# A change to a kernel

A Trainium2 kernel in Tile for eight cores. Each change is traced through the code before it is run; then its result is given, and at the end why.

## The inputs

From the reference program:

~~~python
D_MODEL = 1024
BATCH = 1
SEQ = 1024
DEPTH = 1
N_MIXERS = 2
EPS = 1e-6
GDN_QK_HEADS = 8
GDN_V_HEADS = 16
GDN_HEAD_DIM = 128
GDN_CONV = 4
GDN_CHUNK = 64
GDN_QK_W = GDN_QK_HEADS * GDN_HEAD_DIM
GDN_V_W = GDN_V_HEADS * GDN_HEAD_DIM
GDN_CONV_W = 2 * GDN_QK_W + GDN_V_W
GDN_IN = GDN_CONV_W + GDN_V_W + 2 * GDN_V_HEADS
NSA_HEADS = 16
NSA_GROUPS = 4
NSA_HPG = NSA_HEADS // NSA_GROUPS
NSA_HEAD_DIM = 64
NSA_CMP_LEN = 32
NSA_CMP_STRIDE = 16
NSA_SLC_LEN = 64
NSA_TOP_K = 8
NSA_WINDOW = 512
NSA_QBLOCK = 128
NSA_Q_W = NSA_HEADS * NSA_HEAD_DIM
NSA_KV_W = NSA_GROUPS * NSA_HEAD_DIM
NSA_IN = 2 * NSA_Q_W + 6 * NSA_KV_W + 3 * NSA_HEADS
REL_BUCKETS = 32
REL_MAX_DIST = 128
NEG_INF = -1e30
kernel_name = 'hybrid_gdn_nsa_adaln'
_drawn_inputs = setup_float32
def setup_float32(seed: int = 0) -> dict:
    key = jax.random.key(0)
    ks = jax.random.split(key, 20)
    n_a = (DEPTH + N_MIXERS - 1) // N_MIXERS
    n_b = DEPTH // N_MIXERS
    nrm = lambda k, shape, scale: jax.random.normal(k, shape, jnp.float32) * scale
    dt = jnp.exp(jax.random.uniform(ks[7], (n_a, GDN_V_HEADS), jnp.float32, math.log(1e-3), math.log(1e-1)))
    return {
        'x': nrm(ks[0], (BATCH, SEQ, D_MODEL), 1.0),
        'c': nrm(ks[1], (BATCH, D_MODEL), 1.0),
        'ada_w': nrm(ks[2], (DEPTH, D_MODEL, 3 * D_MODEL), D_MODEL ** -0.5),
        'ada_b': nrm(ks[3], (DEPTH, 3 * D_MODEL), 0.01),
        'norm_g': 1.0 + nrm(ks[4], (DEPTH, D_MODEL), 0.05),
        'gdn_w_in': nrm(ks[5], (n_a, D_MODEL, GDN_IN), D_MODEL ** -0.5),
        'gdn_conv_w': nrm(ks[6], (n_a, GDN_CONV, GDN_CONV_W), GDN_CONV ** -0.5),
        'gdn_a_log': jnp.log(jax.random.uniform(ks[8], (n_a, GDN_V_HEADS), jnp.float32, 1.0, 16.0)),
        'gdn_dt_bias': dt + jnp.log(-jnp.expm1(-dt)),
        'gdn_norm_w': 1.0 + nrm(ks[9], (n_a, GDN_HEAD_DIM), 0.05),
        'gdn_w_out': nrm(ks[10], (n_a, GDN_V_W, D_MODEL), GDN_V_W ** -0.5),
        'nsa_w_in': nrm(ks[11], (n_b, D_MODEL, NSA_IN), D_MODEL ** -0.5),
        'nsa_cmp_pos': nrm(ks[12], (n_b, 2, NSA_CMP_LEN, NSA_HEAD_DIM), 0.1),
        'nsa_cmp_w1': nrm(ks[13], (n_b, 2, NSA_CMP_LEN * NSA_HEAD_DIM, NSA_HEAD_DIM), (NSA_CMP_LEN * NSA_HEAD_DIM) ** -0.5),
        'nsa_cmp_w2': nrm(ks[14], (n_b, 2, NSA_HEAD_DIM, NSA_HEAD_DIM), NSA_HEAD_DIM ** -0.5),
        'nsa_w_out': nrm(ks[15], (n_b, NSA_Q_W, D_MODEL), NSA_Q_W ** -0.5),
        'rel_bias': nrm(ks[16], (REL_BUCKETS, NSA_HEADS), 0.5),
        'final_g': 1.0 + nrm(ks[17], (D_MODEL,), 0.05),
    }
def setup_float32(seed=0):
    import zlib
    import numpy as np
    out = dict(_drawn_inputs(seed))
    spreads = {}
    factors = {'ada_b': 5.087}
    for name, (base, spread) in spreads.items():
        noise = np.random.default_rng([zlib.crc32(name.encode()), seed]).standard_normal(out[name].shape)
        drawn = base * np.exp(spread * noise) if base else spread * noise
        out[name] = jnp.asarray(drawn.astype(out[name].dtype))
    for name, factor in factors.items():
        out[name] = (out[name] * factor).astype(out[name].dtype)
    return out
def setup_inputs():
    return {k: jnp.asarray(v).astype(jnp.bfloat16) for k, v in setup_float32(0).items()}
~~~

## The kernel

This version passes the check below.

~~~python
import concourse.bass as bass
import concourse.tile as tile
from concourse import mybir
from concourse.kernels.custom_comms.mesh import tile_mesh_allgather_device, tile_mesh_alltoall_device
BF = mybir.dt.bfloat16
F16 = mybir.dt.float16
F = mybir.dt.float32
ALU = mybir.AluOpType
AF = mybir.ActivationFunctionType
CORES = ("core_a", "core_b", "hbm")
GROUPS = [list(range(8))]
PIECES = [(0, 256), (256, 256), (512, 256), (768, 256)]
NQ = 4
EPS = 1e-6
def input_shard_spec():
    return {"ada_w": (None, None, CORES), "ada_b": (None, CORES)}
def kernel(tc, ins, outs):
    nc = tc.nc
    V, A, P, T = nc.vector, nc.scalar, nc.gpsimd, nc.tensor
    PE = []
    off = 0
    for s, n in PIECES:
        PE.append((s, n, n // 8, off))
        off += n // 8
    with (
        tc.sbuf_pool(name="const", bufs=1) as cp,
        tc.sbuf_pool(name="work", bufs=2) as wp,
        tc.psum_pool(name="ps", bufs=2) as pp,
        tc.psum_pool(name="ps1", bufs=1) as p1,
    ):
        def run(*gens):
            gens = [g_ if isinstance(g_, tuple) else (g_, 1) for g_ in gens]
            while gens:
                for item in list(gens):
                    for _ in range(item[1]):
                        if next(item[0], 0) == 0:
                            gens.remove(item)
                            break
        def chain(*gens):
            for g_ in gens:
                yield from g_
        def mmt(name="mm"):
            return pp.tile([128, 512], F, name=name, tag="mm")
        def gt(name="g"):
            return p1.tile([128, 512], F, name=name, tag="g")
        misc = p1.tile([128, 512], F, name="misc")
        def sct(w, n):
            if w == "B":
                return misc[:, 0:256]
            return p1.tile([128, n], F, name="sc" + w, tag="sc" + w)
        def ivx():
            return misc[:, 256:512]
        def tpt(name="tp"):
            return tpm
        tpm = p1.tile([128, 1024], BF, name="tpm")
        def ivt(q):
            return p1.tile([128, 512], F, name="iv", tag=f"iv{q % 2}")
        x = ins["x"][0]
        st = cp.tile([19, 128], BF, name="st")
        st2 = cp.tile([25, 128], BF, name="st2")
        ada = cp.tile([128, 8, 384], BF, name="ada")
        nc.scalar.dma_start(out=ada[:], in_=ins["ada_w"][0].rearrange("(k p) c -> p k c", p=128))
        pid = nc.sync.partition_id()
        nc.scalar.dma_start(out=st[0:8, :], in_=ins["c"][0].rearrange("(k p) -> k p", p=128))
        nc.scalar.dma_start(out=st[16:19, :], in_=ins["ada_b"][0].rearrange("(k p) -> k p", p=128))
        nc.scalar.dma_start(out=st[8:16, :], in_=ins["norm_g"][0].rearrange("(k p) -> k p", p=128))
        xs = cp.tile([128, 1024], BF, name="xs")
        for (s, n, tk, o) in PE:
            nc.sync.dma_start(out=xs[o:o + tk, :], in_=x[bass.ds(pid * tk + s, tk), :])
        W = cp.tile([128, 8, 772], BF, name="W")
        win = ins["gdn_w_in"][0].rearrange("(k p) c -> p k c", p=128)
        cw = ins["gdn_conv_w"][0]
        nc.sync.dma_start(out=W[:, :, 128:256], in_=win[:, :, bass.ds(pid * 128 + 1024, 128)])
        nc.sync.dma_start(out=W[:, :, 0:128], in_=win[:, :, bass.ds(pid * 128, 128)])
        nc.sync.dma_start(out=st2[12:16, :], in_=cw[:, bass.ds(pid * 128 + 1024, 128)])
        nc.sync.dma_start(out=st2[8:12, :], in_=cw[:, bass.ds(pid * 128, 128)])
        nc.sync.dma_start(out=W[:, :, 256:512], in_=win[:, :, bass.ds(pid * 256 + 2048, 256)])
        nc.sync.dma_start(out=st2[16:20, :], in_=cw[:, bass.ds(pid * 256 + 2048, 128)])
        nc.sync.dma_start(out=st2[20:24, :], in_=cw[:, bass.ds(pid * 256 + 2176, 128)])
        nc.sync.dma_start(out=st2[24:25, :], in_=ins["gdn_norm_w"][:, :])
        nc.sync.dma_start(out=st2[0:8, :], in_=ins["final_g"][:].rearrange("(k p) -> k p", p=128))
        with nc.allow_non_contiguous_dma(reason="four columns"):
            nc.sync.dma_start(out=W[:, :, 768:770], in_=win[:, :, bass.ds(pid * 2 + 6144, 2)])
            nc.sync.dma_start(out=W[:, :, 770:772], in_=win[:, :, bass.ds(pid * 2 + 6160, 2)])
        al = cp.tile([128, 4], BF, name="al")
        nc.sync.dma_start(out=al[:, 0:2], in_=ins["gdn_a_log"][0:1, bass.ds(pid * 2, 2)].broadcast_to([128, 2]))
        nc.sync.dma_start(out=al[:, 2:4], in_=ins["gdn_dt_bias"][0:1, bass.ds(pid * 2, 2)].broadcast_to([128, 2]))
        nc.sync.dma_start(out=W[:, :, 512:768], in_=win[:, :, bass.ds(pid * 256 + 4096, 256)])
        WO = cp.tile([128, 16, 1024], BF, name="WO")
        wov = ins["gdn_w_out"][0].rearrange("(k p) c -> p k c", p=128)
        ident = cp.tile([128, 128], BF, name="ident")
        ones = cp.tile([128, 128], BF, name="ones")
        nones = cp.tile([128, 128], BF, name="nones")
        tri = cp.tile([128, 128], BF, name="tri")
        onesf = cp.tile([128, 128], F, name="onesf")
        trif = cp.tile([128, 128], F, name="trif")
        mQ = cp.tile([128, 4, 128], BF, name="mQ")
        mA = cp.tile([128, 4, 128], BF, name="mA")
        nhalf = cp.tile([128, 16], F, name="nhalf")
        V.memset(ones[:], 1.0)
        V.memset(nones[:], -1.0)
        V.memset(onesf[:], 1.0)
        V.memset(nhalf[:], -0.5)
        P.affine_select(out=ident[:], in_=ones[:], pattern=[[-1, 128]], base=0, channel_multiplier=1,
                        compare_op=ALU.is_equal, fill=0.0)
        P.affine_select(out=tri[:], in_=ones[:], pattern=[[1, 128]], base=0, channel_multiplier=-1,
                        compare_op=ALU.is_ge, fill=0.0)
        P.affine_select(out=trif[:], in_=onesf[:], pattern=[[1, 128]], base=0, channel_multiplier=-1,
                        compare_op=ALU.is_ge, fill=0.0)
        V.memset(mQ[:], 0.0)
        V.memset(mA[:], 0.0)
        P.affine_select(out=mQ[:], in_=mQ[:], pattern=[[0, 4], [1, 128]], base=0, channel_multiplier=-1,
                        compare_op=ALU.is_ge, fill=-1e30)
        P.affine_select(out=mA[:], in_=mA[:], pattern=[[0, 4], [-1, 128]], base=0, channel_multiplier=1,
                        compare_op=ALU.is_gt, fill=-1e30)
        id64 = cp.tile([128, 4, 64], F16, name="id64")
        masks = cp.tile([128, 3, 64], F16, name="masks")
        bms = []
        for w in (16, 32, 64):
            bm = wp.tile([128, 128 // w, w], BF, name=f"bm{w}", bufs=1)
            P.affine_select(out=bm[:], in_=ones[:].rearrange("p (a b) -> p a b", b=w), pattern=[[-w, 128 // w], [0, w]],
                            base=0, channel_multiplier=1, compare_op=ALU.is_ge, fill=0.0)
            P.affine_select(out=bm[:], in_=bm[:], pattern=[[w, 128 // w], [0, w]], base=w - 1,
                            channel_multiplier=-1, compare_op=ALU.is_ge, fill=0.0)
            bms.append(bm[:].rearrange("p a b -> p (a b)"))
        bs = wp.tile([128, 128], BF, name="bs", bufs=1)
        P.affine_select(out=bs[:], in_=bms[0], pattern=[[-1, 128]], base=0, channel_multiplier=1,
                        compare_op=ALU.is_gt, fill=0.0)
        V.tensor_tensor(out=id64[:, 0, :], in0=ident[:, 0:64], in1=ident[:, 64:128], op=ALU.add)
        V.tensor_copy(id64[:, 1:4, :], id64[:, 0:1, :].broadcast_to([128, 3, 64]))
        for i in range(3):
            V.tensor_tensor(out=masks[:, i, :], in0=bms[i][:, 0:64], in1=bms[i][:, 64:128], op=ALU.add)
        for i in (2, 1):
            V.tensor_tensor(out=masks[:, i, :], in0=masks[:, i, :], in1=masks[:, i - 1, :], op=ALU.subtract)
        V.tensor_tensor(out=masks[:, 0, :], in0=bs[:, 0:64], in1=bs[:, 64:128], op=ALU.add)
        sel = cp.tile([128, 4], F, name="sel")
        V.tensor_tensor(out=sel[:], in0=ident[:, 28:32], in1=ident[:, 60:64], op=ALU.add)
        for j in (2, 3):
            V.tensor_tensor(out=sel[:], in0=sel[:], in1=ident[:, 32 * j + 28:32 * j + 32], op=ALU.add)
        tp = tpt()
        T.transpose(tp[:, 0:19], st[:], ident[0:19, 0:19])
        cs = cp.tile([128, 19], F, name="cs")
        V.tensor_copy(cs[:], tp[:, 0:19])
        ct = cp.tile([128, 8], F, name="ct")
        A.activation(ct[:], cs[:, 0:8], AF.Tanh, scale=0.5)
        cond = cp.tile([128, 8], BF, name="cond")
        V.scalar_tensor_tensor(out=cond[:], in0=ct[:], scalar=1.0, in1=cs[:, 0:8], op0=ALU.add, op1=ALU.mult)
        pm = mmt("pm")
        for j in range(3):
            for k in range(8):
                T.matmul(pm[:, j:j + 1], ada[:, k, j * 128:(j + 1) * 128], cond[:, k:k + 1],
                         start=(k == 0), stop=(k == 7))
        modl = cp.tile([128, 3], F, name="modl")
        V.scalar_tensor_tensor(out=modl[:], in0=pm[:, 0:3], scalar=0.5, in1=cs[:, 16:19], op0=ALU.mult, op1=ALU.add)
        mod8 = cp.tile([128, 8, 3], F, name="mod8")
        tile_mesh_allgather_device(tc, mod8[:], modl[:], "R p f -> S p R f", replica_groups=GROUPS)
        sqj = wp.tile([128, 1024], BF, name="sqj", bufs=1)
        xss = cp.tile([128, 1], F, name="xss")
        A.activation(sqj[:], xs[:], AF.Square, accum_out=xss[:])
        xms = cp.tile([128, 1], F, name="xms")
        V.tensor_scalar(out=xms[:], in0=xss[:], scalar1=1.0 / 1024, scalar2=EPS, op0=ALU.mult, op1=ALU.add)
        xr = cp.tile([128, 1], F, name="xr")
        P.tensor_tensor(out=xr[:], in0=xms[:], in1=nhalf[:, 0:1], op=ALU.pow)
        xn = wp.tile([128, 1024], BF, name="xn", bufs=1)
        V.tensor_scalar(out=xn[:], in0=xs[:], scalar1=xr[:], scalar2=None, op0=ALU.mult)
        modf = mod8[:].rearrange("p r j -> p (r j)")
        gs = cp.tile([128, 8], F, name="gs")
        V.scalar_tensor_tensor(out=gs[:], in0=modf[:, 8:16], scalar=1.0, in1=cs[:, 8:16], op0=ALU.add, op1=ALU.mult)
        xl = [cp.tile([128, 8, 32], BF, name=f"xl{q}") for q in range(NQ)]
        tp = tpt()
        for k in range(8):
            T.transpose(tp[:, k * 128:(k + 1) * 128], xn[:, k * 128:(k + 1) * 128], ident[:])
        pwm = mmt("pwm")
        for i in range(12):
            T.matmul(pwm[:], xn[:, 0:128], xn[:, 0:512], start=True, stop=True)
        tpq = tp[:].rearrange("p (k q t) -> p q k t", k=8, q=4)
        for q in range(NQ):
            xm = wp.tile([128, 8, 32], F, name="xm")
            V.tensor_tensor(out=xm[:], in0=tpq[:, q], in1=gs[:].unsqueeze(2).broadcast_to([128, 8, 32]), op=ALU.mult)
            V.tensor_tensor(out=xl[q][:], in0=xm[:], in1=modf[:, 0:8].unsqueeze(2).broadcast_to([128, 8, 32]), op=ALU.add)
        evall = cp.tile([128, NQ, 2048], BF, name="evall")
        ev = [evall[:, q, :].rearrange("p (r k t) -> p r k t", r=8, k=8) for q in range(NQ)]
        with tc.collective(replica_groups=GROUPS, shared_outs=[evall[:, q, :] for q in range(NQ)], sems=NQ) as cc:
            for q in range(NQ):
                cc.remote_dma_broadcast_einops(evall[:, q, :].rearrange("p (r f) -> p r f", r=8),
                                               xl[q][:].rearrange("p k t -> p (k t)"),
                                               remote_sem=cc.sems[q], repeat="R p f -> S p R f")
            for q in range(NQ):
                cc.wait_inc(cc.sems[q], 16, acquire=[evall[:, q, :]])
        for g in range(4):
            V.tensor_copy(WO[0:1, g * 4, 0:1], ev[NQ - 1][0:1, 0, 0, 0:1])
            nc.sync.dma_start(out=WO[:, g * 4:g * 4 + 4, :], in_=wov[:, g * 4:g * 4 + 4, :])
        tp = tpt()
        T.transpose(tp[:, 0:25], st2[:], ident[0:25, 0:25])
        cs2 = cp.tile([128, 25], F, name="cs2")
        V.tensor_copy(cs2[:], tp[:, 0:25])
        cd = cp.tile([128, 16, 128], BF, name="cd")
        for i in range(16):
            V.tensor_scalar(out=cd[:, i, :], in0=ident[:], scalar1=cs2[:, 8 + i:9 + i], scalar2=None, op0=ALU.mult)
        nw = cp.tile([128, 1], F, name="nw")
        V.tensor_scalar(out=nw[:], in0=cs2[:, 24:25], scalar1=0.5, scalar2=None, op0=ALU.mult)
        xT = cp.tile([128, 8, 128], BF, name="xT")
        tp = tpt()
        for k in range(8):
            T.transpose(tp[:, k * 128:(k + 1) * 128], xs[:, k * 128:(k + 1) * 128], ident[:])
        A.copy(xT[:].rearrange("p k i -> p (k i)"), tp[:])
        halo = [None]
        qkv = cp.tile([128, 4, 1024], BF, name="qkv")
        zs = cp.tile([128, 2, 1024], BF, name="zs")
        Ub, T64b = [], []
        for i in range(NQ):
            u = cp.tile([128, 4, 128], F16, name=f"U{i}")
            P.memset(u[:], 0.0)
            Ub.append(u)
            u = cp.tile([64, 4, 64], F16, name=f"T64{i}")
            P.memset(u[:], 0.0)
            T64b.append(u)
        S = []
        for h in range(2):
            s0 = wp.tile([128, 128], BF, name=f"S{h}", tag=f"S{h}", bufs=3)
            V.memset(s0[:], 0.0)
            S.append(s0)
        def proj(q):
            t0 = q * 256
            pre = wp.tile([128, 4, 259], BF, name="pre")
            if q == 0:
                V.memset(pre[:, :, 0:3], 0.0)
            else:
                V.tensor_copy(pre[:, :, 0:3], halo[0][:, :, 256:259])
            halo[0] = pre
            def mm_w(ps, t):
                for k in range(8):
                    T.matmul(ps[:, t % 2 * 256:(t % 2 + 1) * 256], W[:, k, t * 128:(t + 1) * 128], ev[q][:, :, k, :],
                             start=(k == 0), stop=(k == 7))
            def conv(pc, t):
                for w in range(4):
                    T.matmul(pc[:, t % 2 * 256:(t % 2 + 1) * 256], cd[:, t * 4 + w, :], pre[:, t, w:w + 256],
                             start=(w == 0), stop=(w == 3))
            def tanh(ps):
                th = wp.tile([128, 512], BF, name="th")
                A.activation(th[:], ps[:], AF.Tanh, scale=0.5)
                return th
            def gate2(th, ps, dst):
                V.scalar_tensor_tensor(out=dst, in0=th[:].rearrange("p (t n) -> p t n", t=2), scalar=1.0,
                                       in1=ps[:].rearrange("p (t n) -> p t n", t=2), op0=ALU.add, op1=ALU.mult)
            for tp2 in range(2):
                ps = mmt("pj")
                mm_w(ps, tp2 * 2)
                yield 1
                mm_w(ps, tp2 * 2 + 1)
                A.copy(pre[:, tp2 * 2:tp2 * 2 + 2, 3:259], ps[:].rearrange("p (t n) -> p t n", t=2))
                yield 1
            pc0 = mmt("pc")
            conv(pc0, 0)
            conv(pc0, 1)
            th0 = tanh(pc0)
            yield 1
            pc1 = mmt("pc")
            conv(pc1, 2)
            conv(pc1, 3)
            gate2(th0, pc0, qkv[:, 0:2, t0:t0 + 256])
            th1 = tanh(pc1)
            yield 1
            gate2(th1, pc1, qkv[:, 2:4, t0:t0 + 256])
            pz = mmt("pz")
            mm_w(pz, 4)
            yield 1
            mm_w(pz, 5)
            thz = tanh(pz)
            yield 1
            gate2(thz, pz, zs[:, :, t0:t0 + 256])
            yield 1
        def sm(name, dt=F):
            return cp.tile([128, 8, 2], dt, name=name)
        def bc2(ap):
            return ap.unsqueeze(1).broadcast_to([128, 8, 2])
        beta, xa, ax, ex, lx, g = sm("beta"), sm("xa"), sm("ax"), sm("ex"), sm("lx"), sm("g")
        eg, ed, egt = sm("eg"), sm("ed"), sm("egt")
        ba = cp.tile([128, 8, 4], F, name="ba")
        ea = cp.tile([128, 2], F, name="ea")
        dtb = cp.tile([128, 2], F, name="dtb")
        gc = cp.tile([128, 16], F, name="gc")
        fl = lambda t: t[:].rearrange("p n h -> p (n h)")
        TGs = [cp.tile([128, 4, 128], F16, name=f"TG{q}") for q in range(NQ)]
        A.activation(ea[:], al[:, 0:2], AF.Exp)
        V.tensor_copy(dtb[:], al[:, 2:4])
        def gates():
            bts = []
            for h in range(2):
                pb = ivt(h)
                for q in (2 * h, 2 * h + 1):
                    for k in range(8):
                        j = k % 4
                        T.matmul(pb[32 * j:32 * j + 32, (q % 2) * 256:(q % 2) * 256 + 256], W[:, k, 740:772],
                                 ev[q][:, :, k, :], start=(k < 4), stop=(k >= 4))
                bt = wp.tile([128, 512], F, name="bt", tag="bt", bufs=2)
                (A.copy if h == 0 else V.tensor_copy)(bt[:], pb[:])
                bts.append(bt)
            yield 1
            pba = gt("pba")
            for h in range(2):
                for n in range(4):
                    T.matmul(pba[:, (h * 4 + n) * 4:(h * 4 + n) * 4 + 4], bts[h][:, n * 128:n * 128 + 128], sel[:],
                             start=True, stop=True)
            V.tensor_copy(ba[:].rearrange("p n c -> p (n c)"), pba[:, 0:32])
            V.tensor_tensor(out=xa[:], in0=ba[:, :, 2:4], in1=bc2(dtb[:]), op=ALU.add)
            V.scalar_tensor_tensor(out=ax[:], in0=xa[:], scalar=-1.0, in1=xa[:], op0=ALU.mult, op1=ALU.min)
            A.activation(beta[:], ba[:, :, 0:2], AF.Tanh, scale=0.5)
            A.activation(ex[:], ax[:], AF.Exp)
            A.activation(lx[:], ex[:], AF.Ln, bias=1.0)
            yield 1
            V.tensor_scalar(out=beta[:], in0=beta[:], scalar1=0.5, scalar2=0.5, op0=ALU.mult, op1=ALU.add)
            V.scalar_tensor_tensor(out=lx[:], in0=xa[:], scalar=0.0, in1=lx[:], op0=ALU.max, op1=ALU.add)
            V.scalar_tensor_tensor(out=g[:], in0=lx[:], scalar=-1.0, in1=bc2(ea[:]), op0=ALU.mult, op1=ALU.mult)
            for q in range(NQ):
                P.tensor_tensor(out=TGs[q][:], in0=tri[:].unsqueeze(1).broadcast_to([128, 4, 128]),
                                in1=g[:, q * 2:q * 2 + 2, :].rearrange("p n h -> p (n h)").unsqueeze(2).broadcast_to([128, 4, 128]),
                                op=ALU.mult)
            yield 1
            gfl = g[:].rearrange("p n h -> p (n h)")
            pg = gt("pg")
            T.matmul(pg[:, 0:16], trif[:], gfl, start=True, stop=True)
            T.matmul(pg[:, 16:32], onesf[:], gfl, start=True, stop=True)
            V.tensor_copy(gc[:], pg[:, 0:16])
            A.activation(fl(eg), pg[:, 0:16], AF.Exp)
            V.tensor_tensor(out=fl(ed), in0=pg[:, 16:32], in1=gc[:], op=ALU.subtract)
            A.activation(fl(egt), pg[:, 16:32], AF.Exp)
            A.activation(fl(ed), fl(ed), AF.Exp)
            yield 1
        R = [{} for _ in range(NQ)]
        def decays(q):
            r = R[q]
            TG = TGs[q]
            TGf = TG[:].rearrange("p u c -> p (u c)")
            if q >= 2:
                dec = ada[:].rearrange("p k c -> p (k c)")[:, (q - 2) * 1536:(q - 1) * 1536]
            else:
                dec = cp.tile([128, 1536], BF, name=f"dec{q}")[:]
            egb, DQ, DA = dec[:, 0:512], dec[:, 512:1024], dec[:, 1024:1536]
            pe = gt("pe")
            T.matmul(pe[:], ones[:], TGf, start=True, stop=True)
            A.activation(egb, pe[:], AF.Exp)
            yield 1
            pq = gt("pq")
            T.matmul(pq[:], ones[:], TGf, start=True, stop=False)
            for u in range(4):
                T.matmul(pq[:, u * 128:(u + 1) * 128], TG[:, u, :], nones[:], start=False, stop=False)
            T.matmul(pq[:], ident[:], mQ[:].rearrange("p u c -> p (u c)"), start=False, stop=True)
            A.activation(DQ, pq[:], AF.Exp)
            yield 1
            tp = tpm[:, 0:512]
            for u in range(4):
                T.transpose(tp[:, u * 128:(u + 1) * 128], DQ[:, u * 128:(u + 1) * 128], ident[:])
            A.copy(DA, tp)
            r["egb"], r["DQ"], r["DA"] = egb, DQ, DA
            yield 1
        def pre(q):
            t0 = q * 256
            r = R[q]
            us = slice(q * 2, q * 2 + 2)
            ct_ = lambda name: cp.tile([128, 4, 128], BF, name=f"{name}{q}")
            sq = wp.tile([128, 2, 256], BF, name="sq")
            V.tensor_tensor(out=sq[:], in0=qkv[:, 0:2, t0:t0 + 256], in1=qkv[:, 0:2, t0:t0 + 256], op=ALU.mult)
            yield 1
            pss = ivx()
            for t in (1, 0):
                for n in range(2):
                    T.matmul(pss[:, t * 2 + n:t * 2 + n + 1], sq[:, t, n * 128:(n + 1) * 128], ones[:, 0:1],
                             start=True, stop=True)
            tp = tpm[:, 0:768]
            for n in range(2):
                for t in range(3):
                    T.transpose(tp[:, (n * 3 + t) * 128:(n * 3 + t + 1) * 128],
                                qkv[:, 1 + t, t0 + n * 128:t0 + (n + 1) * 128], ident[:])
            ss = wp.tile([128, 4], F, name="ss")
            V.tensor_scalar(out=ss[:], in0=pss[:, 0:4], scalar1=4 * EPS, scalar2=None, op0=ALU.add)
            rk2 = wp.tile([128, 2], F, name="rk2")
            V.reciprocal(rk2[:], ss[:, 2:4])
            rk = wp.tile([128, 2], F, name="rk")
            P.tensor_tensor(out=rk[:], in0=ss[:, 2:4], in1=nhalf[:, 0:2], op=ALU.pow)
            def bh(ap):
                return ap.unsqueeze(2).broadcast_to([128, 2, 2])
            KV = wp.tile([128, 2, 3, 128], BF, name="KV")
            A.copy(KV[:].rearrange("p n t c -> p (n t c)"), tp)
            aa = cp.tile([128, 2, 2], F, name=f"aa{q}")
            V.tensor_tensor(out=aa[:], in0=beta[:, us, :], in1=bh(rk2[:]), op=ALU.mult)
            c1 = cp.tile([128, 2], F, name=f"c1{q}")
            V.tensor_scalar(out=c1[:], in0=ss[:, 0:2], scalar1=EPS * 128, scalar2=None, op0=ALU.mult)
            sV = wp.tile([128, 2, 2], F, name="sV")
            sW = wp.tile([128, 2, 2], F, name="sW")
            V.scalar_tensor_tensor(out=sW[:], in0=aa[:], scalar=-1.0, in1=eg[:, us, :], op0=ALU.mult, op1=ALU.mult)
            V.scalar_tensor_tensor(out=sV[:], in0=beta[:, us, :], scalar=0.5, in1=bh(rk[:]), op0=ALU.mult, op1=ALU.mult)
            yield 1
            Vb, Kd, QdT = ct_("Vb"), ct_("Kd"), ct_("QdT")
            Kw = wp.tile([128, 4, 128], BF, name="Kw", bufs=3)
            r.update(Kw=Kw, aa=aa, QdT=QdT, Vb=Vb, Kd=Kd, c1=c1)
            for n in range(2):
                for h in range(2):
                    u = n * 2 + h
                    V.tensor_scalar(out=Kw[:, u, :], in0=KV[:, n, 0, :], scalar1=sW[:, n, h:h + 1], scalar2=None, op0=ALU.mult)
                    V.tensor_scalar(out=Kd[:, u, :], in0=KV[:, n, 0, :], scalar1=ed[:, q * 2 + n, h:h + 1], scalar2=None,
                                    op0=ALU.mult)
                    A.activation(Vb[:, u, :], KV[:, n, 1 + h, :], AF.Copy, scale=sV[:, n, h:h + 1])
                yield 1
        def inv(q):
            t0 = q * 256
            r = R[q]
            DQ, DA, egb, aa, Kw = r["DQ"], r["DA"], r["egb"], r["aa"], r["Kw"]
            ct_ = lambda name: cp.tile([128, 4, 128], BF, name=f"{name}{q}")
            W64 = lambda name, n=1: wp.tile([128, n, 4, 64], F16, name=name, tag=f"{name}{q % 2}", bufs=1)
            HB = ((slice(0, 64), slice(0, 64)), (slice(64, 128), slice(64, 128)))
            mk = lambda i: masks[:, i, :].unsqueeze(1).broadcast_to([128, 4, 64])
            v4 = lambda ap: ap.rearrange("p (w u c) -> p w u c", u=4, c=64)
            fc = lambda ap: ap.rearrange("p u c -> p (u c)")
            def mm64(out, lhsT, rhs):
                for u in range(4):
                    for rb, _ in HB:
                        T.matmul(out[rb, u, :], lhsT[rb, u, :], rhs[rb, u, :], start=True, stop=True)
            pG = ivt(q)
            for n in range(2):
                cs_ = slice(t0 + n * 128, t0 + (n + 1) * 128)
                T.matmul(pG[:, n * 256:(n + 1) * 256], qkv[:, 1, cs_], qkv[:, 0:2, cs_], start=True, stop=True)
            pGv = pG[:].rearrange("p (n t c) -> p n t c", n=2, t=2)
            Am = wp.tile([128, 4, 128], F16, name="Am")
            for u in range(4):
                V.scalar_tensor_tensor(out=Am[:, u, :], in0=pGv[:, u // 2, 1, :], scalar=aa[:, u // 2, u % 2:u % 2 + 1],
                                       in1=DA[:, u * 128:u * 128 + 128], op0=ALU.mult, op1=ALU.mult)
            yield 1
            AF_ = W64("AF")
            for rb, cb in HB:
                V.tensor_copy(AF_[rb, 0], Am[rb, :, cb])
            QKD = ct_("QKD")
            for n in range(2):
                V.tensor_tensor(out=QKD[:, n * 2:n * 2 + 2, :],
                                in0=pGv[:, n, 0, :].unsqueeze(1).broadcast_to([128, 2, 128]),
                                in1=DQ[:, n * 256:n * 256 + 256].rearrange("p (h c) -> p h c", h=2), op=ALU.mult)
            r["QKD"] = QKD
            B = W64("B0", 3)
            V.tensor_tensor(out=B[:, 0], in0=AF_[:, 0], in1=mk(0), op=ALU.mult)
            yield 1
            V.transpose(fc(B[:, 2]), fc(B[:, 0]))
            V.tensor_tensor(out=B[:, 1], in0=id64[:], in1=B[:, 0], op=ALU.subtract)
            U, T64 = Ub[q], T64b[q]
            yield 1
            p = v4(ivt(q)[:])
            mm64(p[:, 0], B[:, 2], B[:, 0])
            mm64(p[:, 1], B[:, 0], B[:, 2])
            B1 = W64("B1", 3)
            A.copy(B1[:, 0], p[:, 0])
            V.tensor_copy(B1[:, 2], p[:, 1])
            yield 1
            p = v4(ivt(q)[:])
            px = v4(ivx())
            mm64(p[:, 0], B1[:, 2], B1[:, 0])
            mm64(p[:, 1], B1[:, 0], B1[:, 2])
            mm64(px[:, 0], B1[:, 2], B[:, 1])
            B2 = W64("B2", 3)
            A.copy(B2[:, 0:3:2], p)
            V.tensor_tensor(out=B2[:, 1], in0=px[:, 0], in1=B[:, 1], op=ALU.add)
            Lo = W64("Lo", 2)
            V.tensor_tensor(out=Lo[:, 0], in0=AF_[:, 0], in1=mk(1), op=ALU.mult)
            yield 1
            p = v4(ivt(q)[:])
            mm64(p[:, 1], B2[:, 0], B2[:, 2])
            mm64(p[:, 0], B2[:, 2], B2[:, 1])
            B3 = W64("B3", 3)
            A.copy(B3[:, 2], p[:, 1])
            V.tensor_tensor(out=B3[:, 1], in0=p[:, 0], in1=B2[:, 1], op=ALU.add)
            V.tensor_tensor(out=Lo[:, 1], in0=AF_[:, 0], in1=mk(2), op=ALU.mult)
            yield 1
            p = v4(ivt(q)[:])
            mm64(p[:, 0], B3[:, 2], B3[:, 1])
            SU = W64("SU0", 2)
            V.tensor_tensor(out=SU[:, 0], in0=p[:, 0], in1=B3[:, 1], op=ALU.add)
            yield 1
            V.transpose(fc(SU[:, 1]), fc(SU[:, 0]))
            QdT = r["QdT"]
            V.tensor_tensor(out=QdT[:, 0:2, :],
                            in0=qkv[:, 0, t0:t0 + 128].unsqueeze(1).broadcast_to([128, 2, 128]),
                            in1=egb[:, 0:256].rearrange("p (h c) -> p h c", h=2), op=ALU.mult)
            yield 1
            for i in (0, 1):
                p = v4(ivt(q)[:])
                mm64(p[:, 0], Lo[:, i], SU[:, 1])
                Z = W64("Z")
                V.tensor_tensor(out=Z[:, 0], in0=id64[:], in1=p[:, 0], op=ALU.subtract)
                yield 1
                p = v4(ivt(q)[:])
                if i == 0:
                    mm64(p[:, 0], Z[:, 0], SU[:, 0])
                    mm64(p[:, 1], SU[:, 0], Z[:, 0])
                    SU1 = W64("SU1", 2)
                    A.copy(SU1[:, 0], p[:, 0])
                    V.tensor_copy(SU1[:, 1], p[:, 1])
                    SU = SU1
                else:
                    mm64(p[:, 1], SU[:, 0], Z[:, 0])
                    for u in range(4):
                        T.matmul(p[0:64, 0, u, :], Z[0:64, 0, u, :], SU[0:64, 0, u, :], start=True, stop=True)
                    V.tensor_copy(U[64:128, :, 64:128], p[64:128, 1])
                    A.copy(T64[:], p[0:64, 0])
                    A.copy(U[0:64, :, 0:64], p[0:64, 1])
                yield 1
            p2 = ivt(q)
            p2v = p2[0:64, 0:256].rearrange("p (u c) -> p u c", u=4)
            for u in range(4):
                T.matmul(p2v[:, u, :], Am[64:128, u, 0:64], U[64:128, u, 64:128], start=True, stop=True)
            X2 = wp.tile([64, 4, 64], F16, name="X2")
            A.copy(X2[:], p2v)
            V.tensor_tensor(out=QdT[:, 2:4, :],
                            in0=qkv[:, 0, t0 + 128:t0 + 256].unsqueeze(1).broadcast_to([128, 2, 128]),
                            in1=egb[:, 256:512].rearrange("p (h c) -> p h c", h=2), op=ALU.mult)
            yield 1
            p3 = ivt(q)
            p3v = p3[0:64, 0:256].rearrange("p (u c) -> p u c", u=4)
            for u in range(4):
                T.matmul(p3v[:, u, :], T64[:, u, :], X2[:, u, :], start=True, stop=True)
            V.tensor_scalar(out=U[0:64, :, 64:128], in0=p3v, scalar1=-1.0, scalar2=None, op0=ALU.mult)
            r["U"] = U
            yield 1
            pw = ivt(q)
            for u in range(4):
                T.matmul(pw[:, u * 128:(u + 1) * 128], Kw[:, u, :], U[:, u, :], start=True, stop=True)
            wT = ct_("wT")
            A.copy(wT[:].rearrange("p u c -> p (u c)"), pw[:])
            r["wT"] = wT
            yield 1
        lag = []
        def drain():
            for g_ in list(lag):
                if next(g_, 0) == 0:
                    lag.remove(g_)
        def outgate(q, n, pov):
            r, og, ch = R[q], ogs[q], q * 2 + n
            oss = wp.tile([128, 2], F, name="oss")
            jk = wp.tile([128, 128], BF, name="jk")
            for h in range(2):
                A.activation(jk[:], pov[:, h, :], AF.Square, accum_out=oss[:, h:h + 1])
            orr = wp.tile([128, 2], F, name="orr")
            V.tensor_scalar(out=orr[:], in0=oss[:], scalar1=1.0 / 128, scalar2=r["c1"][:, n:n + 1], op0=ALU.mult,
                            op1=ALU.add)
            P.tensor_tensor(out=orr[:], in0=orr[:], in1=nhalf[:, 0:2], op=ALU.pow)
            yield 1
            ogt = wp.tile([128, 2, 128], BF, name="ogt")
            for h in range(2):
                A.activation(ogt[:, h, :], pov[:, h, :], AF.Copy, scale=orr[:, h:h + 1])
            yield 1
            tp = tpm[:, 768:1024]
            for h in range(2):
                T.transpose(tp[:, h * 128:(h + 1) * 128], ogt[:, h, :], ident[:])
            for h in range(2):
                V.scalar_tensor_tensor(out=og[:, n * 4:n * 4 + 4, h, :],
                                       in0=tp[:, h * 128:(h + 1) * 128].rearrange("p (d t) -> p d t", d=4), scalar=nw[:],
                                       in1=zs[:, h, ch * 128:ch * 128 + 128].rearrange("p (d t) -> p d t", d=4),
                                       op0=ALU.mult, op1=ALU.mult)
            yield 1
        def scan(q):
            r = R[q]
            for n in range(2):
                ch = q * 2 + n
                pvs = sct("A", 512)
                pv, psn = pvs[:, 0:256], pvs[:, 256:512]
                for h in range(2):
                    u = n * 2 + h
                    T.matmul(pv[:, h * 128:(h + 1) * 128], r["U"][:, u, :], r["Vb"][:, u, :], start=True, stop=False)
                    T.matmul(pv[:, h * 128:(h + 1) * 128], r["wT"][:, u, :], S[h][:], start=False, stop=True)
                vn = wp.tile([128, 2, 128], BF, name="vn")
                A.copy(vn[:].rearrange("p h c -> p (h c)"), pv)
                drain()
                yield 1
                if ch < 7:
                    for h in range(2):
                        T.matmul(psn[:, h * 128:(h + 1) * 128], r["Kd"][:, n * 2 + h, :], vn[:, h, :],
                                 start=True, stop=True)
                po = sct("B", 256) if n == 0 else gt("po")[:, 0:256]
                pov = po.rearrange("p (h c) -> p h c", h=2)
                So = list(S)
                if ch < 7:
                    for h in range(2):
                        sn = wp.tile([128, 128], BF, name=f"S{h}", tag=f"S{h}", bufs=3)
                        V.scalar_tensor_tensor(out=sn[:], in0=S[h][:], scalar=egt[:, ch, h:h + 1],
                                               in1=psn[:, h * 128:(h + 1) * 128], op0=ALU.mult, op1=ALU.add)
                        S[h] = sn
                for h in range(2):
                    u = n * 2 + h
                    T.matmul(pov[:, h, :], r["QdT"][:, u, :], So[h][:], start=True, stop=False)
                    T.matmul(pov[:, h, :], r["QKD"][:, u, :], vn[:, h, :], start=False, stop=True)
                drain()
                lag.append(outgate(q, n, pov))
                yield 1
        def finish():
            while lag:
                drain()
                yield 1
        oas = {}
        ya = evall[:].rearrange("p q f -> p (q f)").rearrange("p (r f) -> p r f", r=8)
        yo = cp.tile([128, 1024], BF, name="yo")
        def exchange(pi):
            og = ogs[pi]
            s, ln, tk, o = PE[pi]
            oa = cp.tile([128, 8, 2, tk], BF, name=f"oa{pi}")
            tile_mesh_alltoall_device(tc, oa[:].rearrange("p r h t -> p r (h t)"), og[:].rearrange("p r h t -> p r (h t)"),
                                      replica_groups=GROUPS)
            oas[pi] = oa
        def out_piece(pi):
            s, ln, tk, o = PE[pi]
            oa = oas[pi]
            py = mmt("py")
            pyv = py[:, 0:8 * tk].rearrange("p (m t) -> p m t", m=8)
            for m in range(8):
                for k in range(16):
                    T.matmul(pyv[:, m, :], WO[:, k, m * 128:(m + 1) * 128], oa[:, k // 2, k % 2, :],
                             start=(k == 0), stop=(k == 15))
                if m % 2:
                    yield 1
            x1 = wp.tile([128, 8, tk], F, name="x1")
            V.tensor_tensor(out=x1[:], in0=pyv, in1=modf[:, 16:24].unsqueeze(2).broadcast_to([128, 8, tk]), op=ALU.mult)
            V.tensor_tensor(out=x1[:], in0=x1[:], in1=xT[:, :, o:o + tk], op=ALU.add)
            sq = wp.tile([128, 8, tk], BF, name="sqx")
            A.activation(sq[:], x1[:], AF.Square)
            yield 1
            ps = mmt("pso")
            pr = slice(32 * pi, 32 * pi + 32)
            for m in range(8):
                T.matmul(ps[pr, 0:1], sq[:, m, :], ones[:, 0:1], start=(m == 0), stop=(m == 7))
            rr = wp.tile([128, 1], F, name="rr")
            V.tensor_scalar(out=rr[pr], in0=ps[pr, 0:1], scalar1=1.0 / 1024, scalar2=EPS, op0=ALU.mult, op1=ALU.add)
            P.tensor_tensor(out=rr[pr], in0=rr[pr], in1=nhalf[pr, 0:1], op=ALU.pow)
            xo = wp.tile([128, 8, tk], BF, name="xo")
            V.tensor_tensor(out=xo[:], in0=x1[:], in1=cs2[:, 0:8].unsqueeze(2).broadcast_to([128, 8, tk]), op=ALU.mult)
            yield 1
            tp = tpt()
            for m in range(8):
                T.transpose(tp[pr, m * 128:(m + 1) * 128], xo[:, m, :], ident[:])
            A.activation(yo[pr, 0:512], tp[pr, 0:512], AF.Copy, scale=rr[pr])
            V.tensor_scalar(out=yo[pr, 512:1024], in0=tp[pr, 512:1024], scalar1=rr[pr], scalar2=None, op0=ALU.mult)
            yield 1
        def gather(p0, p1):
            pr = slice(32 * p0, 32 * p1)
            tile_mesh_allgather_device(tc, ya[pr], yo[pr], "R p f -> S p R f", replica_groups=GROUPS)
            for pi in range(p0, p1):
                s, ln, tk, o = PE[pi]
                nc.sync.dma_start(out=outs[0][0, s:s + ln, :].rearrange("(r t) c -> t r c", r=8),
                                  in_=ya[32 * pi:32 * pi + 32])
        ogs = [cp.tile([128, 8, 2, tk], BF, name=f"og{i}") for i, (s, ln, tk, o) in enumerate(PE)]
        def xch(pi):
            exchange(pi)
            yield 1
        with tc.manual_schedule(engines={mybir.EngineType.PE, mybir.EngineType.Activation, mybir.EngineType.DVE}):
            run(proj(0))
            run(gates(), proj(1))
            run(chain(decays(0), decays(1)), chain(pre(0), pre(1)))
            run(inv(0), inv(1), (chain(decays(2), proj(2), pre(2), decays(3), proj(3), pre(3)), 2))
            run(chain(scan(0), scan(1)), inv(2), inv(3))
            run(finish())
            exchange(0)
            exchange(1)
            run(chain(scan(2), scan(3)), chain(out_piece(0), out_piece(1)))
            run(finish())
            exchange(2)
            exchange(3)
            run(out_piece(2))
            gather(0, 3)
            run(out_piece(3))
            gather(3, 4)
~~~

## The check

Each version is built for the chip and then run in the instruction-level simulator with its race detector on. The run must end, and the outputs must be finite and agree with the reference within bounds. A version can fail by a data race, a semaphore race, a deadlock, NaN or inf, wrong values, a read of memory that it has not written, or a refusal by the build. The simulator fills memory that was never written with NaN and refuses most reads of bytes that still belong to an earlier tile. Tile gives a tile its slot at its first write; tiles of one tag take their slots in the order in which the code first writes them, while other ready work may be reordered; a deadlock over slots is found when the kernel is built.

## Change 1, to the kernel above

~~~diff
--- before.py
+++ after.py
@@ -36,6 +36,14 @@
                         if next(item[0], 0) == 0:
                             gens.remove(item)
                             break
+        def mix(*gens):
+            gens = list(gens)
+            while gens:
+                for g_ in list(gens):
+                    if next(g_, 0) == 0:
+                        gens.remove(g_)
+                    else:
+                        yield 1
         def chain(*gens):
             for g_ in gens:
                 yield from g_
@@ -133,7 +141,7 @@
         for i in (2, 1):
             V.tensor_tensor(out=masks[:, i, :], in0=masks[:, i, :], in1=masks[:, i - 1, :], op=ALU.subtract)
         V.tensor_tensor(out=masks[:, 0, :], in0=bs[:, 0:64], in1=bs[:, 64:128], op=ALU.add)
-        sel = cp.tile([128, 4], F, name="sel")
+        sel = cp.tile([128, 4], F16, name="sel")
         V.tensor_tensor(out=sel[:], in0=ident[:, 28:32], in1=ident[:, 60:64], op=ALU.add)
         for j in (2, 3):
             V.tensor_tensor(out=sel[:], in0=sel[:], in1=ident[:, 32 * j + 28:32 * j + 32], op=ALU.add)
@@ -216,10 +224,9 @@
             P.memset(u[:], 0.0)
             T64b.append(u)
         S = []
-        for h in range(2):
-            s0 = wp.tile([128, 128], BF, name=f"S{h}", tag=f"S{h}", bufs=3)
-            V.memset(s0[:], 0.0)
-            S.append(s0)
+        s0 = wp.tile([128, 2, 128], BF, name="sn", bufs=3)
+        V.memset(s0[:], 0.0)
+        S += [s0[:, 0, :], s0[:, 1, :]]
         def proj(q):
             t0 = q * 256
             pre = wp.tile([128, 4, 259], BF, name="pre")
@@ -282,6 +289,7 @@
         gc = cp.tile([128, 16], F, name="gc")
         fl = lambda t: t[:].rearrange("p n h -> p (n h)")
         TGs = [cp.tile([128, 4, 128], F16, name=f"TG{q}") for q in range(NQ)]
+        dg = cp.tile([128, 14, 128], F16, name="dg")
         A.activation(ea[:], al[:, 0:2], AF.Exp)
         V.tensor_copy(dtb[:], al[:, 2:4])
         def gates():
@@ -293,7 +301,7 @@
                         j = k % 4
                         T.matmul(pb[32 * j:32 * j + 32, (q % 2) * 256:(q % 2) * 256 + 256], W[:, k, 740:772],
                                  ev[q][:, :, k, :], start=(k < 4), stop=(k >= 4))
-                bt = wp.tile([128, 512], F, name="bt", tag="bt", bufs=2)
+                bt = wp.tile([128, 512], F16, name="bt", tag="bt", bufs=2)
                 (A.copy if h == 0 else V.tensor_copy)(bt[:], pb[:])
                 bts.append(bt)
             yield 1
@@ -327,6 +335,10 @@
             A.activation(fl(egt), pg[:, 16:32], AF.Exp)
             A.activation(fl(ed), fl(ed), AF.Exp)
             yield 1
+            for ch in range(7):
+                for h in range(2):
+                    P.tensor_scalar(out=dg[:, ch * 2 + h, :], in0=ident[:], scalar1=egt[:, ch, h:h + 1], scalar2=None,
+                                    op0=ALU.mult)
         R = [{} for _ in range(NQ)]
         def decays(q):
             r = R[q]
@@ -360,7 +372,7 @@
             us = slice(q * 2, q * 2 + 2)
             ct_ = lambda name: cp.tile([128, 4, 128], BF, name=f"{name}{q}")
             sq = wp.tile([128, 2, 256], BF, name="sq")
-            V.tensor_tensor(out=sq[:], in0=qkv[:, 0:2, t0:t0 + 256], in1=qkv[:, 0:2, t0:t0 + 256], op=ALU.mult)
+            A.activation(sq[:], qkv[:, 0:2, t0:t0 + 256], AF.Square)
             yield 1
             pss = ivx()
             for t in (1, 0):
@@ -398,7 +410,7 @@
                 for h in range(2):
                     u = n * 2 + h
                     V.tensor_scalar(out=Kw[:, u, :], in0=KV[:, n, 0, :], scalar1=sW[:, n, h:h + 1], scalar2=None, op0=ALU.mult)
-                    V.tensor_scalar(out=Kd[:, u, :], in0=KV[:, n, 0, :], scalar1=ed[:, q * 2 + n, h:h + 1], scalar2=None,
+                    P.tensor_scalar(out=Kd[:, u, :], in0=KV[:, n, 0, :], scalar1=ed[:, q * 2 + n, h:h + 1], scalar2=None,
                                     op0=ALU.mult)
                     A.activation(Vb[:, u, :], KV[:, n, 1 + h, :], AF.Copy, scale=sV[:, n, h:h + 1])
                 yield 1
@@ -528,8 +540,10 @@
         lag = []
         def drain():
             for g_ in list(lag):
-                if next(g_, 0) == 0:
+                if next(g_[0], 0) == 0:
                     lag.remove(g_)
+                    if g_[2] == 1:
+                        exchange(g_[1])
         def outgate(q, n, pov):
             r, og, ch = R[q], ogs[q], q * 2 + n
             oss = wp.tile([128, 2], F, name="oss")
@@ -553,7 +567,6 @@
                                        in0=tp[:, h * 128:(h + 1) * 128].rearrange("p (d t) -> p d t", d=4), scalar=nw[:],
                                        in1=zs[:, h, ch * 128:ch * 128 + 128].rearrange("p (d t) -> p d t", d=4),
                                        op0=ALU.mult, op1=ALU.mult)
-            yield 1
         def scan(q):
             r = R[q]
             for n in range(2):
@@ -563,30 +576,28 @@
                 for h in range(2):
                     u = n * 2 + h
                     T.matmul(pv[:, h * 128:(h + 1) * 128], r["U"][:, u, :], r["Vb"][:, u, :], start=True, stop=False)
-                    T.matmul(pv[:, h * 128:(h + 1) * 128], r["wT"][:, u, :], S[h][:], start=False, stop=True)
+                    T.matmul(pv[:, h * 128:(h + 1) * 128], r["wT"][:, u, :], S[h], start=False, stop=True)
                 vn = wp.tile([128, 2, 128], BF, name="vn")
                 A.copy(vn[:].rearrange("p h c -> p (h c)"), pv)
                 drain()
                 yield 1
-                if ch < 7:
-                    for h in range(2):
-                        T.matmul(psn[:, h * 128:(h + 1) * 128], r["Kd"][:, n * 2 + h, :], vn[:, h, :],
-                                 start=True, stop=True)
-                po = sct("B", 256) if n == 0 else gt("po")[:, 0:256]
-                pov = po.rearrange("p (h c) -> p h c", h=2)
                 So = list(S)
                 if ch < 7:
                     for h in range(2):
-                        sn = wp.tile([128, 128], BF, name=f"S{h}", tag=f"S{h}", bufs=3)
-                        V.scalar_tensor_tensor(out=sn[:], in0=S[h][:], scalar=egt[:, ch, h:h + 1],
-                                               in1=psn[:, h * 128:(h + 1) * 128], op0=ALU.mult, op1=ALU.add)
-                        S[h] = sn
+                        T.matmul(psn[:, h * 128:(h + 1) * 128], dg[:, ch * 2 + h, :], So[h], start=True, stop=False)
+                        T.matmul(psn[:, h * 128:(h + 1) * 128], r["Kd"][:, n * 2 + h, :], vn[:, h, :],
+                                 start=False, stop=True)
+                    sn = wp.tile([128, 2, 128], BF, name="sn", bufs=3)
+                    A.copy(sn[:].rearrange("p h c -> p (h c)"), psn)
+                    S[:] = [sn[:, 0, :], sn[:, 1, :]]
+                po = sct("B", 256) if n == 0 else gt("po")[:, 0:256]
+                pov = po.rearrange("p (h c) -> p h c", h=2)
                 for h in range(2):
                     u = n * 2 + h
-                    T.matmul(pov[:, h, :], r["QdT"][:, u, :], So[h][:], start=True, stop=False)
+                    T.matmul(pov[:, h, :], r["QdT"][:, u, :], So[h], start=True, stop=False)
                     T.matmul(pov[:, h, :], r["QKD"][:, u, :], vn[:, h, :], start=False, stop=True)
                 drain()
-                lag.append(outgate(q, n, pov))
+                lag.append((outgate(q, n, pov), q, n))
                 yield 1
         def finish():
             while lag:
@@ -643,22 +654,14 @@
                 nc.sync.dma_start(out=outs[0][0, s:s + ln, :].rearrange("(r t) c -> t r c", r=8),
                                   in_=ya[32 * pi:32 * pi + 32])
         ogs = [cp.tile([128, 8, 2, tk], BF, name=f"og{i}") for i, (s, ln, tk, o) in enumerate(PE)]
-        def xch(pi):
-            exchange(pi)
-            yield 1
         with tc.manual_schedule(engines={mybir.EngineType.PE, mybir.EngineType.Activation, mybir.EngineType.DVE}):
             run(proj(0))
             run(gates(), proj(1))
-            run(chain(decays(0), decays(1)), chain(pre(0), pre(1)))
-            run(inv(0), inv(1), (chain(decays(2), proj(2), pre(2), decays(3), proj(3), pre(3)), 2))
+            run(chain(mix(decays(0), pre(0)), inv(0)), chain(mix(decays(1), pre(1)), inv(1)),
+                (chain(mix(proj(2), decays(2)), mix(proj(3), pre(2), decays(3)), pre(3)), 2))
             run(chain(scan(0), scan(1)), inv(2), inv(3))
-            run(finish())
-            exchange(0)
-            exchange(1)
             run(chain(scan(2), scan(3)), chain(out_piece(0), out_piece(1)))
             run(finish())
-            exchange(2)
-            exchange(3)
             run(out_piece(2))
             gather(0, 3)
             run(out_piece(3))
~~~

### Trace

1. The hunks in order.
 - `mix` is added: a round-robin generator that yields once per sub-step.
 - `sel` and `bt` go from F to F16.
 - State `S` becomes two slices of one tile [128,2,128] named "sn", bufs=3.
 - `dg` [128,14,128] F16 is added, 3584 bytes a partition, filled by Pool after the last yield of `gates`.
 - The square in `pre` moves from DVE to ACT. `Kd` moves from DVE to Pool.
 - `lag` holds tuples, and `drain` calls `exchange(q)` when the n=1 item ends. `outgate` loses its last yield.
 - `scan` folds the decay into PSUM by a `dg` matmul, then copies `psn` to `sn` on ACT.
 - `xch`, one `finish` and four explicit exchanges go. The third `run` is regrouped with `mix`. `Kw` (tag "Kw", bufs=3) is untouched, but its writers and readers move in trace order.

2. Does F16 break the gates matmul? `T.matmul(pba..., bts[h][...], sel[:])` now has both operands F16. `sel` holds 0 and 1, and each output column picks the four partial sums that `pb` left in the four quadrants. Rows 0..27 of each quadrant meet zeros in `sel` and are finite. The rounding is about 5e-4 relative on logits of order one. This is legal and small.

3. Is `dg` written before it is read, and are its operands legal? `P.tensor_scalar(out=dg[:, ch * 2 + h, :], in0=ident[:], scalar1=egt[...])` uses SBUF only; the Trainium skill denies GpSimd PSUM. ch runs 0..6, so indices 0..13 fill the 14 planes. The code sits after the fourth `yield 1`, so the fifth `next` on `gates` executes it before returning 0, inside the second `run`. `egt` is produced before it by `A.activation(fl(egt), ...)`. The first reader is `scan(0)`. This closes. `Kd` on Pool reads `KV` and `ed`, both SBUF.

4. Does the PSUM group in `scan` accumulate properly? `pvs` is one bank, with pv at 0:256 and psn at 256:512. For h=0, `dg` has start=True and `Kd` has start=False; then h=1 repeats this. The start at h=1 clears the bits of the whole bank, but the h=0 group is already finished, as is pv. The `dg` matmul does not need `vn`, but it writes the bank that `A.copy(vn..., pv)` reads; that copy is traced earlier on the same tile, and Tile serializes two engines on one bank of one tensor. `So = list(S)` is taken before `S[:] =`, so pov reads the old state. The dg F16 by state BF product mixes dtypes just as `Kw` (BF) by `U` (F16) does.

5. Do `lag` and the exchanges come in a usable order? `outgate` now takes three calls. og(0,1) is appended at the end of scan(0). Its three calls fall on scan(1) n=0 drain 1, n=0 drain 2 and n=1 drain 1; the third calls `exchange(0)`. og(0,0) has finished by then. In the fifth `run`, og(1,1) ends at scan(2) n=1 drain 1, the third round, so `oas[1]` exists then. `out_piece(0)` yields 7 times, so `out_piece(1)` starts in round 8. exchange(2) falls in scan(3) n=1, and exchange(3) in `finish`. `misc[:, 0:256]` is rewritten at the next n=0, after segment 2 of the earlier outgate; "po" on tag g is likewise read before its next use. No KeyError and no overwrite follows. What `tile_mesh_alltoall_device` issues is not printed.

6. Do the regrouped generators read what is ready? `inv(0)` is chained after `mix(decays(0), pre(0))`. `pre(2)` follows `proj(2)`, and `proj(3)` follows `proj(2)` for `halo`. Each gt tile in `decays` is written and read inside one segment, as are the `tpm` transposes and their copies. Values are therefore available in trace order.

7. Slots: does any tag hold more live tiles than it has buffers? `KV` has 2 slots. pre(0) and pre(1) write it in round 4 and last read it in round 7; pre(2) writes it later. `Kw` has 3 slots and four writers, pre(0)..pre(3). Its last reader is in `inv(q)`: `T.matmul(pw[...], Kw[:, u, :], U[:, u, :], ...)`. So Kw of pre(3) needs the slot of Kw of pre(0), freed only by the `pw` matmuls of inv(0). The order has to be counted.

8. Segment counts.
 - `decays` has 3 yields and `pre` has 4, with the first Kw write in its third step.
 - `proj` has 9: four from the tp2 loop, then th0, th1, first pz half, thz, last gate.
 - `inv` has 15: Am, B0, id64, B1, B2, B3, SU0, SU transpose, four from the i loop, X2, U corner, and then pw as step 15.

9. Before the change, inv(0) step k ran in round k, so `pw` fell in round 15. The third generator ran 2 steps a round: 3+9+4+3+9 = 28 steps came before pre(3). Its third step was step 31, in round 16. The write of Kw(3) followed pw by one round, so three slots were just enough.

10. After the change, `mix(decays(0), pre(0))` yields 3+4 = 7 times: d, p, d, p, d, p, p. inv(0) starts in round 8, and `pw` falls in round 7+15 = 22. The third generator, still at weight 2, runs mix(proj(2), decays(2)) in 12 steps and mix(proj(3), pre(2), decays(3)) in 16, then pre(3). That is again 28 steps before pre(3), so Kw(3) is first written at step 31, round 16. Kw(0) and Kw(1) are first written in round 6, and Kw(2) at step 20, round 10. All three slots are then held.

11. Can that write simply wait? `V.tensor_scalar(out=Kw[:, u, :], ...)` is on DVE, and `manual_schedule` lists DVE, PE and Activation, so these engines follow the traced order. In round 16 inv(0) is at step 9, the first Z. Before pw(0) come further DVE operations traced later: the Z subtraction at step 11, `V.tensor_copy(U[64:128, :, 64:128], ...)` at step 12, and `V.tensor_scalar(out=U[0:64, :, 64:128], ...)` at step 14, round 21. pw(0) reads all of `U`. So DVE stops at Kw(3) until pw(0) has read Kw(0), while pw(0) waits for DVE operations behind Kw(3). That is a closed cycle.

12. Could another slot serve? Kw(1) is released in round 22 too, and Kw(2) only by inv(2), in the following `run`. None is free in round 16. `bufs=3` is unchanged, and no other line releases a tile of this tag.

13. The arithmetic, state and exchange edits stand on the printed lines. The regrouping delays inv(0) by seven rounds while leaving pre(3) at round 16, so a fourth Kw is requested from a three-slot tag before its release can be issued. This holds on every schedule that keeps DVE in traced order and is met while the kernel is being built. The forecast is a slot deadlock.

Verdict before the run: it deadlocks (chance of passing: 4 in 100).

### Result

The version deadlocked.

~~~text
concourse.bass_interp.DeadlockException: Deadlock detected!
Tile Kw_1241 (needed by I-1242, InstTensorScalarPtr from kernel.py::412) is waiting for a slot of tag 'Kw' (without tag= or offset=, a tile's tag is its name) of pool 'work' (bufs=3); all of that tag's slots are held by Kw_802, Kw_812, Kw_949.
If the tiles on a line above must be live at the same time, raise bufs= for their tag or give some of them another tag.
Core 0, ins I-1245, InstTensorScalarPtr from kernel.py::412 deadlocked waiting for instruction I-1242, InstTensorScalarPtr from kernel.py::412 to start in instruction I-1245
Core 0, ins I-1248, InstTensorScalarPtr from kernel.py::412 deadlocked waiting for instruction I-1245, InstTensorScalarPtr from kernel.py::412 to start in instruction I-1248
Core 0, ins I-1273, InstTensorCopy from kernel.py::506 deadlocked waiting for instruction I-1251, InstTensorScalarPtr from kernel.py::412 to start in instruction I-1273
Core 0, ins I-1293, InstTensorCopy from kernel.py::506 deadlocked waiting for instruction I-1273, InstTensorCopy from kernel.py::506 to start in instruction I-1293
Core 0, ins I-1295, InstMatmult from kernel.py::430 deadlocked waiting for instruction I-1273, InstTensorCopy from kernel.py::506 to complete in instruction I-1295
Core 0, ins I-1296, InstMatmult from kernel.py::430 deadlocked waiting for instruction I-1273, InstTensorCopy from kernel.py::506 to complete in instruction I-1296
Core 0, ins I-1296, InstMatmult from kernel.py::430 deadlocked waiting for instruction I-1295, InstMatmult from kernel.py::430 to start in instruction I-1296
Core 0, ins I-1297, InstMatmult from kernels/kernel.p
~~~

## Trying a fix

Steps 7 to 12 found this fault. Kw_1241, first written by I-1242, is the Kw of pre(3), and Kw_802, Kw_812 and Kw_949 are those of pre(0), pre(1) and pre(2) in the tag with bufs=3. A fourth slot keeps the new grouping and needs no earlier release.

~~~diff
--- before.py
+++ after.py
@@ -405,5 +405,5 @@
             yield 1
             Vb, Kd, QdT = ct_("Vb"), ct_("Kd"), ct_("QdT")
-            Kw = wp.tile([128, 4, 128], BF, name="Kw", bufs=3)
+            Kw = wp.tile([128, 4, 128], BF, name="Kw", bufs=4)
             r.update(Kw=Kw, aa=aa, QdT=QdT, Vb=Vb, Kd=Kd, c1=c1)
             for n in range(2):
~~~

Only four Kw tiles are ever made, so with four slots none waits for a release. KV, sV, sW, Am and the iv tags are last read before their slots are asked for again. The slot adds 1024 bytes a partition; the printed tiles then total about 205,000 of roughly 213,000 bytes, before whatever the exchange helpers allocate. That space and a second fault hidden in the earlier exchanges are the remaining risks, both moderate. Chance of passing: 87 in 100.

The patched version passed the check.

The run confirms that with `bufs=4` the slot deadlock is gone, and that the printed tiles and the exchanges called from `drain` build and pass; the patched version was not run on a chip. The patch cures the fault: each of the four `Kw` tiles has its own slot, without added order and with the regrouping kept. It gives up 1024 bytes a partition.

## Why change 1 failed

When every slot of a tag is held, a write that needs one waits for the last use, read or write, of one of the held tiles. On engines that keep the traced order, that reader must not itself wait, directly or through other engines, for an instruction that stands behind the write. The rule comes from the code and the message. Before the change, `pw` of `inv(0)` was traced one round ahead of the Kw write of `pre(3)`. After it, `pw` is traced six rounds behind that write and needs DVE results that stand behind it.

On a chip. The build stops while the instructions are being ordered, so no program exists and nothing reaches a chip.

The trace in hindsight. The forecast was right. Step 10 decided it, on the counts of step 8, and step 11 closed the cycle through DVE's order. The operations that step 11 lists start at step 11 of `inv(0)`, while the first copy that the message shows as blocked belongs to step 10 of `inv(0)`, the SU1 copy, which the cycle also contains.

Step 5 left the body of `tile_mesh_alltoall_device` unseen, and step 2 guessed the size of the logits. The patched version keeps the F16 gates, `dg`, the Pool `Kd` and the exchanges called from `drain`, so the check accepts these together.

To carry over. When a regrouping of generators delays a tile's last reader, recount the rounds of that reader and of the write that needs its slot, for each tag with fewer buffers than writers; on engines held to the traced order, a write that precedes the release it needs can block that release.
